# A change to a kernel

A Trainium2 kernel in Tile for eight cores. Each change is traced through the code before it is run; then its result is given, and at the end why.

## The inputs

From the reference program:

~~~python
D_MODEL = 1024
BATCH = 1
SEQ = 1024
DEPTH = 2
HEAD_DIM = 64
N_HEADS_A = 8
N_HEADS_B = 8
W_A = N_HEADS_A * HEAD_DIM
W_B = N_HEADS_B * HEAD_DIM
DILATED_PAIRS = ((128, 1), (512, 4), (2048, 16))
DSW_BLOCK = 64
GRID_W = 64
NA_ROWS = 8
NA_COLS = 16
NA_COL_BLOCK = 16
NA_COL_REGION = NA_COL_BLOCK + NA_COLS
N_HEADS_C = D_MODEL // (2 * HEAD_DIM)
DIFF_BLOCK = 128
D_FF = -(-8 * D_MODEL // (3 * 256)) * 256
RMS_EPS = 1e-6
SUBLN_EPS = 1e-5
kernel_name = "hybrid_dilated_natten_diffattn_encoder"
_drawn_inputs = setup_float32
def setup_float32(seed: int = 0) -> dict:
    key = jax.random.key(0)
    ks = jax.random.split(key, 24)
    f32 = jnp.float32
    def w(k, shape, fan_in):
        return jax.random.normal(k, shape, f32) * fan_in ** -0.5
    def gain(k, n):
        return 1.0 + 0.02 * jax.random.normal(k, (n,), f32)
    D = D_MODEL
    WC = N_HEADS_C * 2 * HEAD_DIM
    return {
        "x": jax.random.normal(ks[0], (BATCH, SEQ, D), f32),
        "a0_norm": gain(ks[1], D),
        "a0_w_in": w(ks[2], (D, 3 * W_A + 3 * W_B), D),
        "a0_w_out": w(ks[3], (W_A + W_B, D), W_A + W_B),
        "a0_rpb": 0.1 * jax.random.normal(ks[4], (N_HEADS_B, 2 * NA_ROWS - 1, 2 * NA_COLS - 1), f32),
        "f0_norm": gain(ks[5], D),
        "f0_w_gate": w(ks[6], (D, D_FF), D),
        "f0_w_up": w(ks[7], (D, D_FF), D),
        "f0_w_down": w(ks[8], (D_FF, D), D_FF),
        "a1_norm": gain(ks[9], D),
        "a1_w_qkv": w(ks[10], (D, 3 * WC), D),
        "a1_w_out": w(ks[11], (WC, D), WC),
        "a1_lam_q1": 0.1 * jax.random.normal(ks[12], (HEAD_DIM,), f32),
        "a1_lam_k1": 0.1 * jax.random.normal(ks[13], (HEAD_DIM,), f32),
        "a1_lam_q2": 0.1 * jax.random.normal(ks[14], (HEAD_DIM,), f32),
        "a1_lam_k2": 0.1 * jax.random.normal(ks[15], (HEAD_DIM,), f32),
        "a1_subln": gain(ks[16], 2 * HEAD_DIM),
        "f1_norm": gain(ks[17], D),
        "f1_w_gate": w(ks[18], (D, D_FF), D),
        "f1_w_up": w(ks[19], (D, D_FF), D),
        "f1_w_down": w(ks[20], (D_FF, D), D_FF),
        "final_norm": gain(ks[21], D),
    }
def setup_float32(seed=0):
    import zlib
    import numpy as np
    out = dict(_drawn_inputs(seed))
    spreads = {}
    factors = {'a0_norm': 5.161,
     'a0_rpb': 4.173,
     'f0_norm': 2.894,
     'a1_norm': 3.099,
     'a1_lam_q2': 200.0,
     'a1_subln': 26.054,
     'f1_norm': 14.59,
     'final_norm': 20.719}
    for name, (base, spread) in spreads.items():
        noise = np.random.default_rng([zlib.crc32(name.encode()), seed]).standard_normal(out[name].shape)
        drawn = base * np.exp(spread * noise) if base else spread * noise
        out[name] = __import__('jax').numpy.asarray(drawn.astype(out[name].dtype))
    for name, factor in factors.items():
        out[name] = (out[name] * factor).astype(out[name].dtype)
    return out
def setup_inputs():
    return {k: jnp.asarray(v).astype(jnp.bfloat16) for k, v in setup_float32(0).items()}
~~~

## The kernel

This version passes the check below.

~~~python
import math
from contextlib import ExitStack
import numpy as np
import concourse.bass as bass
from concourse import mybir
from concourse.kernels.custom_comms.mesh import tile_mesh_allgather_device, tile_mesh_alltoall_device
A = mybir.AluOpType
F = mybir.ActivationFunctionType
X = mybir.AxisListType.X
BF, F16, F32 = mybir.dt.bfloat16, mybir.dt.float16, mybir.dt.float32
GROUPS = [list(range(8))]
MESH = ("core_a", "core_b", "hbm")
NEG = -30000.0
WB = 12
OUTSTANDING = 3
LAM_INIT = 0.8 - 0.6 * math.exp(-0.3 * 1)
KT_RANGE = [(0, 3), (0, 3), (0, 4), (1, 5), (2, 6), (3, 7), (4, 7), (4, 7)]
def input_shard_spec():
    return {"a0_rpb": (MESH, None, None)}
def _strips():
    d = np.abs(np.arange(1920)[None, :] - 896 - np.arange(128)[:, None]).astype(np.float64)
    cnt = (d <= 64).astype(float) + ((d % 4 == 0) & (d <= 256)) + (d % 16 == 0)
    sa, sc = [], []
    for h in range(8):
        slope = 2.0 ** (-(h + 1))
        sa.append(np.where(cnt > 0, -slope * d + np.log(np.maximum(cnt, 1)), NEG))
        sc.append(-slope * d)
    return np.stack(sa).astype(np.float16), np.stack(sc).astype(np.float16)
def _masks():
    c = np.arange(64)
    wc = np.clip(c - 8, 0, 48)
    ok = (c[None, :] >= wc[:, None]) & (c[None, :] < wc[:, None] + 16)
    col = np.where(ok, 0.0, NEG)
    col = np.concatenate([col, col], 0)
    r2 = np.arange(128) // 64
    e = np.arange(5)[:, None, None] - 2
    dr = 2 * e + np.arange(2)[None, :, None] - r2[None, None, :]
    row = np.where((dr >= -4) & (dr <= 3), 0.0, NEG)
    row = np.broadcast_to(row.transpose(2, 0, 1)[:, :, :, None], (128, 5, 2, 64)).reshape(128, 640)
    return col.astype(np.float16), row.astype(np.float16)
def kernel(tc, ins, outs):
    nc = tc.nc
    sa_np, sc_np = _strips()
    col_np, row_np = _masks()
    c_sa = nc.inline_tensor(sa_np)
    c_sc = nc.inline_tensor(sc_np)
    c_col = nc.inline_tensor(col_np)
    c_row = nc.inline_tensor(row_np)
    c_id = nc.inline_tensor(np.eye(128, dtype=np.float16))
    consts = dict(sa=c_sa, sc=c_sc, col=c_col, row=c_row, id=c_id)
    ET = mybir.EngineType
    with ExitStack() as st:
        pools = (st.enter_context(tc.sbuf_pool(name="cst", bufs=1)), st.enter_context(tc.sbuf_pool(name="wp", bufs=1)),
                 st.enter_context(tc.sbuf_pool(name="act", bufs=1)), st.enter_context(tc.sbuf_pool(name="sc", bufs=2)),
                 st.enter_context(tc.psum_pool(name="ps", bufs=1)))
        with tc.manual_schedule(engines={ET.PE, ET.Activation, ET.DVE, ET.SP, ET.Pool}):
            _body(tc, ins, outs, consts, *pools)
def _body(tc, ins, outs, consts, cst, wp, ap, sp, ps):
    nc = tc.nc
    V, S, T, G = nc.vector, nc.scalar, nc.tensor, nc.gpsimd
    scratch = nc.dram_tensor("rpb_scratch", [64, 15 * 127], BF)
    pid = nc.sync.partition_id()
    def big(shape, dt, name):
        return ps.tile(shape, dt, name=name, tag="big", bufs=2)
    def small(shape, dt, name):
        return ps.tile(shape, dt, name=name, tag="small", bufs=4)
    stream = []
    gate = [None]
    def sync_dep(a, b):
        tc.add_manual_dep(a.ins, b.ins.name, mybir.DependencyInfo(mybir.DependencyClass.Sync, mybir.DependencyReason.DATA), reason="stream")
    def push(out, in_, chain=True):
        d = nc.sync.dma_start(out=out, in_=in_)
        if chain and len(stream) >= OUTSTANDING:
            sync_dep(d, stream[-OUTSTANDING])
        if gate[0] is not None:
            sync_dep(d, gate[0])
            gate[0] = None
        stream.append(d)
        return d
    def wtile(name, dt=BF, shape=(128, 8, 512)):
        return wp.tile(list(shape), dt, name=name, tag="w", bufs=WB)
    def load_cols(name, src, c0, n=512):
        t = wtile(name)
        for h in range(2):
            push(t[:, 4 * h:4 * h + 4, 0:n], src[h * 512:(h + 1) * 512, c0:c0 + n].rearrange("(k p) f -> p k f", p=128))
        return t
    def load_rows(name, src, r0, n=512):
        t = wtile(name)
        tv = t[:].rearrange("p (c h) f -> p c (h f)", c=4)
        for c in range(0, n // 128, 2):
            push(tv[:, c:c + 2, :], src[r0 + c * 128:r0 + (c + 2) * 128, :].rearrange("(c p) f -> p c f", p=128))
        return t
    ones = cst.tile([1, 1], F32, name="ones")
    G.memset(ones[:], 1.0)
    onesb = cst.tile([128, 1], BF, name="onesb")
    G.memset(onesb[:], 1.0)
    mhalf = cst.tile([128, 8], F32, name="mhalf")
    G.memset(mhalf[:], -0.5)
    warm = cst.tile([128, 512], BF, name="warm")
    V.memset(warm[:], 0.0)
    wps = small([128, 512], F32, "wps")
    def spin(t, n):
        for i in range(n):
            T.matmul(t[:, 0:512], lhsT=warm[:, 0:128], rhs=warm[:], start=True, stop=True)
    spin(wps, 6)
    idf = cst.tile([128, 128], F16, name="idf")
    S.dma_start(out=idf[:], in_=consts["id"][:, :])
    grow0 = cst.tile([8, 128], BF, name="grow0")
    S.dma_start(out=grow0[:], in_=ins["a0_norm"].rearrange("(k p) -> k p", p=128))
    act0 = cst.tile([1, 2], F32, name="act0")
    S.activation(act0[:, 0:1], ones[:], F.Exp)
    hT0 = [wtile(f"hT0{h}", F16, (128, 8, 8, 64)) for h in range(2)]
    class Gathers:
        def __init__(self, dsts):
            self.dsts, self.inc = dsts, {}
            self.cm = tc.collective(replica_groups=GROUPS, shared_outs=list(dsts), sems=len(dsts))
            self.cc = self.cm.__enter__()
        def send(self, i, src, pattern):
            with tc.spectator_scope("gather", notify=False):
                self.inc[i] = self.cc.remote_dma_broadcast_einops(self.dsts[i], src, remote_sem=self.cc.sems[i], repeat=pattern)
        def wait(self, i):
            with tc.spectator_scope("gather", notify=False):
                self.cc.wait_inc(self.cc.sems[i], self.inc[i], acquire=[self.dsts[i]])
        def close(self):
            self.cm.__exit__(None, None, None)
    ag0 = Gathers([t[:] for t in hT0])
    xown = ap.tile([128, 1024], BF, name="xown")
    for h in range(2):
        push(xown[h * 64:h * 64 + 64, :], ins["x"][0, bass.ds(pid * 64 + h * 512, 64), :], False)
    w0 = wtile("w0", BF, (128, 8, 6, 64))
    for j in (1, 0, 2):
        for hf in range(2):
            push(w0[:, :, 2 * j + hf, :],
                 ins["a0_w_in"][:, bass.ds(pid * 64 + (3 * hf + j) * 512, 64)].rearrange("(k p) f -> p k f", p=128), False)
    rp = sp.tile([64, 15, 127], BF, name="rp", tag="bB1")
    G.memset(rp[:], 0.0)
    rsrc = ins["a0_rpb"]
    G.dma_start(out=rp[:, :, 48:79], in_=bass.AP(rsrc[0].tensor, rsrc[0].offset, [[0, 64], [31, 15], [1, 31]]))
    push(scratch[:, :], rp[:].rearrange("p a b -> p (a b)"), False)
    def late_loads(after):
        gate[0] = after
        push(colm[:], consts["col"][:, :], False)
        push(rowm[:], consts["row"][:, :], False)
        for r2 in range(2):
            push(graw[r2 * 64:(r2 + 1) * 64], bass.AP(sten, 63 + (1 - r2) * 127, [[L - 1, 64], [127, 14], [1, 64]]), False)
        push(stripA[:], consts["sa"][bass.ds(pid, 1), :, :].rearrange("o p f -> (o p) f"), False)
        for i, n in enumerate(gnames):
            push(grow[8 * i:8 * i + 8, :], ins[n].rearrange("(k p) -> k p", p=128), False)
        push(grow[24:25, :], ins["a1_subln"][:].unsqueeze(0), False)
        for i, n in enumerate(("a1_lam_q1", "a1_lam_k1", "a1_lam_q2", "a1_lam_k2")):
            push(lamv[:, i, :], ins[n][:].unsqueeze(0).to_broadcast([128, 64]), False)
    stripA = cst.tile([128, 1920], F16, name="stripA")
    grow = cst.tile([25, 128], BF, name="grow")
    gnames = ("f0_norm", "a1_norm", "f1_norm")
    colm = cst.tile([128, 64], F16, name="colm")
    rowm = cst.tile([128, 640], F16, name="rowm")
    graw = cst.tile([128, 14, 64], BF, name="graw")
    L = 15 * 127
    sten = scratch[:, :].tensor
    lamv = cst.tile([128, 4, 64], BF, name="lamv")
    idb = cst.tile([128, 128], BF, name="idb")
    V.tensor_copy(idb[:], idf[:])
    id32 = cst.tile([128, 128], F32, name="id32")
    V.tensor_copy(id32[:], idf[:])
    pg0 = small([128, 8], BF, "pg0")
    T.transpose(pg0[:], grow0[:], idb[0:8, 0:8])
    gall = cst.tile([128, 33], F32, name="gall")
    gains = {n: gall[:, 8 * i:8 * i + 8] for i, n in enumerate(("a0_norm",) + gnames)}
    subl = cst.tile([128, 1], F32, name="subl")
    def rstd_of(ss, n, eps, tag, width=1):
        ms = sp.tile([128, width], F32, name=f"ms_{tag}")
        G.tensor_scalar(ms[:], ss, 1.0 / n, eps, A.mult, A.add)
        r = sp.tile([128, width], F32, name=f"rstd_{tag}")
        G.tensor_tensor(r[:], ms[:], mhalf[:, 0:width], A.pow)
        return r
    def a2a(src, shape, name, dt=F16):
        dst = ap.tile(shape, dt, name=name, tag=name[:-1])
        tile_mesh_alltoall_device(tc, dst[:], src[:], replica_groups=GROUPS)
        return dst
    x = ap.tile([128, 2, 8, 64], F32, name="x")
    class OutProj:
        def __init__(self, RY, wo, tag):
            self.RY, self.wo, self.first = RY, wo, None
            self.yp = small([128, 8, 64], F32, f"yp{tag}")
        def mm(self, m0, m1):
            for m in range(m0, m1):
                for r in range(8):
                    q = T.matmul(self.yp[:, m, :], lhsT=self.wo[m // 4][:, r, (m % 4) * 128:(m % 4) * 128 + 128], rhs=self.RY[:, r, :],
                                 start=(r == 0), stop=(r == 7))
                    self.first = self.first or q
    def add_half(yp, h, scale=1.0):
        V.scalar_tensor_tensor(x[:, h], yp, scale, x[:, h], A.mult, A.add)
    def make_hT(hT, h, pre):
        V.tensor_tensor(hT[:, :, h * 64:h * 64 + 64], x[:, h], gains[f"{pre}_norm"].unsqueeze(2).to_broadcast([128, 8, 64]), A.mult)
    def rstd_sq(src):
        sq = sp.tile([128, 8, 64], BF, name="sq")
        S.activation(sq[:], src, F.Square)
        return sq
    def rstd_half(src, tag, dup=1, psf=small):
        return rstd_ss(rstd_sq(src), tag, dup, psf)
    def rstd_ss(sq, tag, dup=1, psf=small):
        n = 64 * dup
        pr = psf([128, 8], F32, f"ssp{tag}")
        for k in range(8):
            for d in range(dup):
                T.matmul(pr[d * 64:d * 64 + 64, 0:1], lhsT=sq[:, k, :], rhs=onesb[:], start=(k == 0), stop=(k == 7))
        ms = sp.tile([128, 1], F32, name="msh")
        V.tensor_scalar(ms[0:n], pr[0:n, 0:1], 1.0 / 1024, 1e-6, A.mult, A.add)
        rs = sp.tile([128, 1], F32, name="rsh", bufs=4)
        G.tensor_tensor(rs[0:n], ms[0:n], mhalf[0:n, 0:1], A.pow)
        return rs
    def row_half(rs, rows, h, tag, scales, psf=small):
        pr = psf([128, 64], F32, f"rowp{tag}")
        T.matmul(pr[:], lhsT=rs[0:64, 0:1].to_broadcast([64, 128]), rhs=id32[0:64, 0:64], start=True, stop=True)
        for row, sc in zip(rows, scales):
            S.activation(row[:, h * 64:h * 64 + 64], pr[:], F.Copy, scale=sc)
    class Ffn:
        SIZES = [512] * 5 + [256]
        def __init__(self, pre, tag, pdt, pscale):
            self.pre, self.tag, self.pdt, self.pscale = pre, tag, pdt, pscale
            self.w = {}
            self.todo = [(k, j) for j in range(6) for k in "gud"]
            self.hT = ap.tile([128, 8, 128], F16, name=f"hTf{tag}", tag="hT", bufs=2)
            self.row = sp.tile([128, 128], F32, name=f"row{tag}", tag="row")
            self.rowu = self.row if pscale == 1.0 else sp.tile([128, 128], F32, name=f"rowu{tag}", tag="rowu", bufs=1)
            self.pr, self.ps, self.pend, self.yp, self.started = {}, {}, [], None, set()
        def load(self, n):
            for k, j in self.todo[:n]:
                sz, nm = self.SIZES[j], f"{self.pre}{k}{j}"
                if k == "d":
                    self.w[k, j] = load_rows(nm, ins[f"{self.pre}_w_down"], j * 512, sz)
                else:
                    self.w[k, j] = load_cols(nm, ins[f"{self.pre}_w_{'gate' if k == 'g' else 'up'}"], j * 512, sz)
            self.todo = self.todo[n:]
        def prep(self, h):
            make_hT(self.hT, h, self.pre)
        def rows(self, h, rs, psf=small):
            if self.pscale == 1.0:
                row_half(rs, [self.row], h, f"f{self.tag}{h}", [1.0], psf)
            else:
                row_half(rs, [self.row, self.rowu], h, f"f{self.tag}{h}", [1.0, 1.0 / self.pscale], psf)
        def geom(self, h):
            return (128, slice(0, 128)) if h is None else (64, slice(h * 64, h * 64 + 64))
        def mm(self, j, h=None):
            m = self.SIZES[j] // 128
            nt, ts = self.geom(h)
            self.ps[j, h] = []
            for k in "gu":
                p = small([128, 4, nt], F32, f"{k}{self.tag}{j}{h}")
                for c in range(m):
                    for kc in range(8):
                        T.matmul(p[:, c, :], lhsT=self.w[k, j][:, kc, c * 128:(c + 1) * 128], rhs=self.hT[:, kc, ts], start=(kc == 0), stop=(kc == 7))
                self.ps[j, h].append(p)
        def ev(self, j, h=None):
            m = self.SIZES[j] // 128
            nt, ts = self.geom(h)
            g, u = self.ps[j, h]
            t1 = sp.tile([128, 4, nt], F32, name="t1")
            V.tensor_tensor(t1[:, 0:m, :], g[:, 0:m, :], self.row[:, ts].unsqueeze(1).to_broadcast([128, m, nt]), A.mult)
            sg = sp.tile([128, 4, nt], F32, name="sg")
            S.activation(sg[:, 0:m, :], t1[:, 0:m, :], F.Silu)
            V.tensor_tensor(sg[:, 0:m, :], sg[:, 0:m, :], self.rowu[:, ts].unsqueeze(1).to_broadcast([128, m, nt]), A.mult)
            pr = sp.tile([128, 4, nt], self.pdt, name=f"pr{self.tag}", tag="pr", bufs=5)
            V.tensor_tensor(pr[:, 0:m, :], u[:, 0:m, :], sg[:, 0:m, :], A.mult)
            self.pr[j, h] = pr
            self.pend.append((j, h))
        def flush(self, n=1):
            for j, h in self.pend[:n]:
                self.down(j, h)
            self.pend = self.pend[n:]
        def unit(self, j, h=None):
            old = len(self.pend)
            self.mm(j, h)
            self.ev(j, h)
            if old:
                self.flush()
        def down(self, j, h=None):
            if self.yp is None:
                self.yp = big([128, 8, 128], F32, f"fy{self.tag}")
            m = self.SIZES[j] // 128
            ts = slice(0, 128) if h is None else slice(h * 64, h * 64 + 64)
            wdj = self.w["d", j][:].rearrange("p (c h) f -> p c (h f)", c=4)
            for c in range(m):
                for o in range(8):
                    st_ = o // 4 not in self.started
                    self.started.add(o // 4)
                    T.matmul(self.yp[:, o, ts], lhsT=wdj[:, c, o * 128:(o + 1) * 128], rhs=self.pr[j, h][:, c, :],
                             start=st_, stop=(j == 5 and c == m - 1), skip_group_check=True)
        def out(self, h):
            return self.yp[:, :, h * 64:h * 64 + 64]
    def second_half(f, op, pre):
        add_half(op.yp[:], 1)
        f.prep(1)
        f.mm(pre, 0)
        rs = rstd_half(x[:, 1], f"f{f.tag}1", psf=big)
        f.ev(pre, 0)
        f.mm(0, 1)
        f.rows(1, rs, big)
        f.ev(0, 1)
        f.load(18)
        f.flush()
        for j in range(1, pre + 1):
            f.unit(j, 1)
            f.flush()
    def enter_ffn(f, op, RY, wo):
        add_half(op.yp[:], 0)
        f.prep(0)
        sq = rstd_sq(x[:, 0])
        S.activation(act0[:, 0:1], ones[:], F.Silu)
        f.mm(0, 0)
        rs = rstd_ss(sq, f"f{f.tag}0", psf=big)
        op1 = OutProj(RY, wo, f"a{f.tag}1")
        op1.mm(0, 3)
        gate[0] = op1.first
        f.rows(0, rs, big)
        op1.mm(3, 8)
        f.ev(0, 0)
        second_half(f, op1, 1)
    QK0 = ap.tile([128, 2, 1024], F16, name="QK0", tag="RQ")
    xt = small([128, 8, 128], BF, "xt")
    for k in range(8):
        T.transpose(xt[:, k, :], xown[:, k * 128:(k + 1) * 128], idb[:])
    ss0 = sp.tile([128, 2], F32, name="ss0")
    junk = sp.tile([128, 1024], BF, name="sqjunk", tag="pA")
    S.activation(junk[:, 0:512], xown[:, 0:512], F.Square, accum_out=ss0[:, 0:1])
    V.tensor_tensor_reduce(junk[:, 512:1024], xown[:, 512:1024], xown[:, 512:1024], 1.0, 0.0, A.mult, A.add, ss0[:, 1:2])
    ms0 = sp.tile([128, 1], F32, name="ms0")
    V.tensor_scalar(ms0[:], ss0[:, 1:2], 1.0 / 1024, 1e-6, A.mult, A.add)
    V.scalar_tensor_tensor(ms0[:], ss0[:, 0:1], 1.0 / 1024, ms0[:], A.mult, A.add)
    V.tensor_copy(gall[:, 0:8], pg0[:])
    rs0 = sp.tile([128, 1], F32, name="rs0")
    G.tensor_tensor(rs0[:], ms0[:], mhalf[:, 0:1], A.pow)
    rowp0 = small([128, 128], F32, "rowp0")
    T.matmul(rowp0[:], lhsT=rs0[:, 0:1].to_broadcast([128, 128]), rhs=id32[:], start=True, stop=True)
    hg0 = [sp.tile([128, 8, 64], F32, name="hg") for h in range(2)]
    for h in range(2):
        V.tensor_tensor(hg0[h][:], xt[:, :, h * 64:h * 64 + 64], gains["a0_norm"].unsqueeze(2).to_broadcast([128, 8, 64]), A.mult)
    for h in range(2):
        hn = ap.tile([128, 8, 64], F16, name=f"hn0{h}", tag=f"hn{h}")
        q = V.tensor_tensor(hn[:], hg0[h][:], rowp0[:, h * 64:h * 64 + 64].unsqueeze(1).to_broadcast([128, 8, 64]), A.mult)
        ag0.send(h, hn[:], "R p k t -> S p k R t")
    late_loads(q)
    for h in range(2):
        ag0.wait(h)
    ag0.close()
    hT0 = [t[:].rearrange("p k r t -> p k (r t)") for t in hT0]
    for h in range(2):
        S.copy(x[:, h], xt[:, :, h * 64:h * 64 + 64])
    spin(wps, 13)
    def proj0(h, j):
        acc = small([128, 512], F32, f"qk0{h}{j}")
        for kc in range(8):
            q = T.matmul(acc[:], lhsT=w0[:, kc, 2 * j:2 * j + 2, :].rearrange("p a d -> p (a d)"), rhs=hT0[h][:, kc, :],
                         start=(kc == 0), stop=(kc == 7))
            if h == 1 and j == 1 and kc == 0:
                gate[0] = q
        if j:
            V.tensor_copy(QK0[:, j, h * 512:h * 512 + 256], acc[:, 0:256])
            S.copy(QK0[:, j, h * 512 + 256:h * 512 + 512], acc[:, 256:512])
        else:
            S.activation(QK0[:, j, h * 512:(h + 1) * 512], acc[:], F.Copy, scale=0.125)
    proj0(0, 1)
    proj0(0, 0)
    pg = small([128, 25], BF, "pg")
    T.transpose(pg[:], grow[:], idb[0:25, 0:25])
    gB = cst.tile([128, 896], F16, name="gB")
    V.tensor_tensor(gB[:].rearrange("p (j k) -> p j k", k=64), graw[:], colm[:].unsqueeze(1).to_broadcast([128, 14, 64]), A.add)
    gM = cst.tile([128, 640], F16, name="gM")
    V.tensor_tensor(gM[:], gB[:, 128:768], rowm[:], A.add)
    proj0(1, 1)
    V.tensor_copy(gall[:, 8:33], pg[:])
    V.tensor_scalar(subl[:], gall[:, 32:33], 1.0 - LAM_INIT, None, A.mult)
    wo0 = []
    for i in range(2):
        t = wtile(f"wo0{i}")
        for hf in range(2):
            push(t[hf * 64:hf * 64 + 64],
                 ins["a0_w_out"][hf * 512:(hf + 1) * 512, i * 512:(i + 1) * 512].rearrange("(r p) n -> p r n", p=64))
        wo0.append(t)
    f0 = Ffn("f0", 0, F16, 16.0)
    f0.load(10)
    V0 = ap.tile([128, 8, 128], F16, name="V0", tag="RV")
    YT = [ap.tile([128, 8, 64], F16, name=f"YT0{h}", tag=f"YT{h}") for h in range(2)]
    sAs, sBs, st2s, bAs, bBs, pAs, pBs, ys0 = ({} for _ in range(8))
    def s0A(b):
        sAs[b] = sA = big([128, 1024], F32, f"sA{b}")
        st2s[b] = sp.tile([128, 4], F32, name="st2", bufs=4)
        for half in range(2):
            T.matmul(sA[:, half * 512:(half + 1) * 512], lhsT=QK0[0:64, 0, b * 128:(b + 1) * 128],
                     rhs=QK0[0:64, 1, half * 512:(half + 1) * 512], start=True, stop=True)
    def s0B(b):
        lo, hi = KT_RANGE[b]
        sBs[b] = sB = big([128, 1024], F32, f"sB{b}")
        for half in range(2):
            k0 = lo + half * 4
            k1 = min(hi + 1, k0 + 4)
            if k1 > k0:
                T.matmul(sB[:, half * 512:half * 512 + (k1 - k0) * 128], lhsT=QK0[64:128, 0, b * 128:(b + 1) * 128],
                         rhs=QK0[64:128, 1, k0 * 128:k1 * 128], start=True, stop=True)
    def nkb(b):
        return KT_RANGE[b][1] - KT_RANGE[b][0] + 1
    def ttrA(b):
        bAs[b] = sp.tile([128, 1024], F32, name="bA")
        V.tensor_tensor_reduce(bAs[b][:], sAs[b][:], stripA[:, (7 - b) * 128:(7 - b) * 128 + 1024], -1.0, 3e38, A.add, A.min, st2s[b][:, 0:1])
    def ttrB(b):
        nk = nkb(b) * 128
        if 2 <= b <= 5:
            biasB = gM[:]
        else:
            e0 = KT_RANGE[b][0] - b + 3
            biasB = gB[:, e0 * 128:e0 * 128 + nk]
        bBs[b] = sp.tile([128, 1024], F32, name="bB", tag="bB1")
        V.tensor_tensor_reduce(bBs[b][:, 0:nk], sBs[b][:, 0:nk], biasB, -1.0, 3e38, A.add, A.min, st2s[b][:, 1:2])
    def expA(b):
        pAs[b] = sp.tile([128, 1024], F16, name="pA")
        S.activation(pAs[b][:], bAs[b][:], F.Exp, scale=-1.0, bias=st2s[b][:, 0:1], accum_out=st2s[b][:, 2:3])
    def expB(b):
        nk = nkb(b) * 128
        pBs[b] = sp.tile([128, 1024], F16, name="pB", tag="pB1")
        S.activation(pBs[b][:, 0:nk], bBs[b][:, 0:nk], F.Exp, scale=-1.0, bias=st2s[b][:, 1:2], accum_out=st2s[b][:, 3:4])
    s0A(0)
    s0B(0)
    ttrA(0)
    expA(0)
    ttrB(0)
    vps = []
    for h in range(2):
        vp = small([128, 4, 128], F32, f"vp0{h}")
        vps.append(vp)
        for t in range(4):
            for kc in range(8):
                T.matmul(vp[:, t, :], lhsT=hT0[h][:, kc, t * 128:t * 128 + 128],
                         rhs=w0[:, kc, 4:6, :].rearrange("p a d -> p (a d)"), start=(kc == 0), stop=(kc == 7))
        if h == 0:
            s0A(1)
    s0B(1)
    V.tensor_copy(V0[:, 0:4, :], vps[0][:])
    RY0, os0 = {}, {}
    def fin0(b):
        rl = sp.tile([128, 2], F32, name="rl", bufs=3)
        V.reciprocal(rl[:], st2s[b][:, 2:4])
        ys0[b] = y = sp.tile([128, 128], F16, name="y")
        V.tensor_tensor(y[:].rearrange("p (h d) -> p h d", h=2), os0[b][:].rearrange("p (h d) -> p h d", h=2),
                        rl[:].unsqueeze(2).to_broadcast([128, 2, 64]), A.mult)
    for b in range(8):
        lo, nb = KT_RANGE[b][0], nkb(b)
        expB(b)
        if b == 0:
            S.copy(V0[:, 4:8, :], vps[1][:])
        if b < 7:
            ttrA(b + 1)
            expA(b + 1)
        if b > 0:
            fin0(b - 1)
        ptA = small([128, 8, 128], F16, f"ptA{b}")
        for k in range(8):
            T.transpose(ptA[:, k, :], pAs[b][:, k * 128:(k + 1) * 128], idf[:])
        pT = sp.tile([128, 13, 128], F16, name="pT")
        V.tensor_copy(pT[:, 0:8, :], ptA[:])
        if b == 7:
            op = OutProj(RY0[0], wo0, "a00")
            op.mm(0, 3)
        ptB = small([128, 1024], F16, f"ptB{b}")
        for k in range(nb):
            T.transpose(ptB[:, k * 128:(k + 1) * 128], pBs[b][:, k * 128:(k + 1) * 128], idf[:])
        if b > 0:
            T.transpose(ptB[:, 640:768], ys0[b - 1][:], idf[:])
        S.copy(pT[:, 8:8 + nb, :], ptB[:, 0:nb * 128].rearrange("p (k q) -> p k q", q=128))
        if b > 0:
            c = (b - 1) % 4
            S.copy(YT[(b - 1) // 4][:, 2 * c:2 * c + 2, :], ptB[:, 640:768].rearrange("p (r t) -> p r t", r=2))
            if c == 3:
                RY0[0] = a2a(YT[0], [128, 8, 64], "RY00")
        if b < 7:
            ttrB(b + 1)
        if b < 6:
            s0A(b + 2)
        if b == 1:
            proj0(1, 0)
        if b == 7:
            op.mm(3, 6)
        os0[b] = o = small([128, 128], F32, f"o0{b}")
        for k in range(8):
            T.matmul(o[:, 0:64], lhsT=pT[:, k, :], rhs=V0[:, k, 0:64], start=(k == 0), stop=(k == 7))
        for k in range(nb):
            T.matmul(o[:, 64:128], lhsT=pT[:, 8 + k, :], rhs=V0[:, lo + k, 64:128], start=(k == 0), stop=(k == nb - 1))
        if b < 6:
            s0B(b + 2)
    op.mm(6, 8)
    fin0(7)
    yt = small([128, 128], F16, "yt7")
    T.transpose(yt[:], ys0[7][:], idf[:])
    S.copy(YT[1][:, 6:8, :], yt[:].rearrange("p (r t) -> p r t", r=2))
    RY0[1] = a2a(YT[1], [128, 8, 64], "RY10")
    enter_ffn(f0, op, RY0[1], wo0)
    w1 = wtile("w1", BF, (128, 8, 3, 128))
    for i in range(3):
        push(w1[:, :, i, :], ins["a1_w_qkv"][:, bass.ds(pid * 128 + i * 1024, 128)].rearrange("(k p) f -> p k f", p=128))
    stripC = cst.tile([128, 1920], F16, name="stripC")
    push(stripC[:], consts["sc"][bass.ds(pid, 1), :, :].rearrange("o p f -> (o p) f"))
    gfin = cst.tile([128, 512], BF, name="gfin")
    for h in range(2):
        push(gfin[h * 64:h * 64 + 64, :], ins["final_norm"][h * 512:(h + 1) * 512].unsqueeze(0).to_broadcast([64, 512]))
    wo1 = [load_cols(f"wo1{i}", ins["a1_w_out"], i * 512) for i in range(2)]
    f1 = Ffn("f1", 1, BF, 1.0)
    QK1 = ap.tile([128, 2, 1024], F16, name="QK1", tag="RQ")
    RV = ap.tile([128, 8, 128], F16, name="RV1", tag="RV")
    hA = [wtile(f"hA{h}", F16, (128, 8, 8, 64)) for h in range(2)]
    def norm_gather(h, psf):
        add_half(f0.out(h), h, 16.0)
        hg = sp.tile([128, 8, 64], F32, name="hg")
        V.tensor_tensor(hg[:], x[:, h], gains["a1_norm"].unsqueeze(2).to_broadcast([128, 8, 64]), A.mult)
        sq = rstd_sq(x[:, h])
        yield
        rs = rstd_ss(sq, f"a1{h}", psf=psf)
        yield
        row = sp.tile([128, 64], F32, name="row1")
        row_half(rs, [row], 0, f"a1{h}", [1.0], psf)
        hn = ap.tile([128, 8, 64], F16, name=f"hn{h}", tag=f"hn{h}")
        V.tensor_tensor(hn[:], hg[:], row[:].unsqueeze(1).to_broadcast([128, 8, 64]), A.mult)
        ag1.send(h, hn[:], "R p k t -> S p k R t")
        ag1.wait(h)
        yield
    def qk1(h, j):
        al = hA[h][:].rearrange("p k r t -> p k (r t)")
        acc = small([128, 512], F32, f"qk1{h}{j}")
        for kc in range(8):
            q = T.matmul(acc[:], lhsT=w1[:, kc, j, :], rhs=al[:, kc, :], start=(kc == 0), stop=(kc == 7))
            if h == 1 and j == 1 and kc == 0:
                gate[0] = q
            if kc % 2:
                yield
        c0 = h * 512
        if j:
            V.tensor_copy(QK1[:, j, c0:c0 + 256], acc[:, 0:256])
            S.copy(QK1[:, j, c0 + 256:c0 + 512], acc[:, 256:512])
        else:
            S.activation(QK1[:, j, c0:c0 + 512], acc[:], F.Copy, scale=0.125)
    def step(gen, n=9):
        for _ in range(n):
            if next(gen, 1):
                return
    def v1(h):
        al = hA[h][:].rearrange("p k r t -> p k (r t)")
        vp = small([128, 4, 128], F32, f"vp1{h}")
        for t in range(4):
            for kc in range(8):
                T.matmul(vp[:, t, :], lhsT=al[:, kc, t * 128:(t + 1) * 128], rhs=w1[:, kc, 2, :], start=(kc == 0), stop=(kc == 7))
        if h:
            V.tensor_copy(RV[:, 4 * h:4 * h + 4, :], vp[:])
        else:
            S.copy(RV[:, 4 * h:4 * h + 4, :], vp[:])
    for u in ((2, 0), (3, 0), (4, 0), (5, 0), (2, 1)):
        f0.unit(*u)
    lsum = cst.tile([128, 2], F32, name="lsum")
    ljunk = cst.tile([128, 64], F32, name="ljunk")
    for i in range(2):
        V.tensor_tensor_reduce(ljunk[:], lamv[:, 2 * i, :], lamv[:, 2 * i + 1, :], 1.0, 0.0, A.mult, A.add, lsum[:, i:i + 1])
    ag1 = Gathers([t[:] for t in hA])
    n0 = norm_gather(0, big)
    next(n0)
    f0.mm(3, 1)
    next(n0)
    f0.ev(3, 1)
    f0.flush()
    next(n0)
    f0.unit(4, 1)
    f0.unit(5, 1)
    f0.flush()
    lexp = cst.tile([128, 2], F32, name="lexp")
    S.activation(lexp[:], lsum[:], F.Exp)
    n1 = norm_gather(1, big)
    next(n1)
    k0, q0 = qk1(0, 1), qk1(0, 0)
    step(k0, 3)
    next(n1)
    step(k0)
    step(q0, 2)
    next(n1)
    step(q0)
    ag1.close()
    nlam = cst.tile([128, 1], F32, name="nlam")
    V.scalar_tensor_tensor(nlam[:], lexp[:, 1:2], -LAM_INIT, lexp[:, 0:1], A.add, A.subtract)
    idl = cst.tile([128, 128], F32, name="idl")
    V.tensor_scalar(idl[:], idf[:], nlam[:], None, A.mult)
    v1(0)
    spin(big([128, 512], F32, "spin1"), 4)
    step(qk1(1, 1))
    f1.load(9)
    YT1 = [ap.tile([128, 8, 64], F16, name=f"YT1{h}", tag=f"YT{h}") for h in range(2)]
    ss1, st1, bb1, pp1, os1, y1, aTs, nl0 = ({} for _ in range(8))
    def s1(*todo):
        for b, i in todo:
            if i == 0:
                ss1[b], bb1[b], pp1[b] = {}, {}, {}
                st1[b] = sp.tile([128, 4], F32, name="st2", bufs=4)
            ss1[b][i] = big([128, 1024], F32, f"s1{b}{i}")
        for b, i in todo:
            for half in range(2):
                T.matmul(ss1[b][i][:, half * 512:(half + 1) * 512], lhsT=QK1[i * 64:i * 64 + 64, 0, b * 128:(b + 1) * 128],
                         rhs=QK1[i * 64:i * 64 + 64, 1, half * 512:(half + 1) * 512], start=True, stop=True)
    def ttr1(b, i):
        bb1[b][i] = sp.tile([128, 1024], F32, name=f"b1{i}", tag=("bA", "bB1")[i])
        V.tensor_tensor_reduce(bb1[b][i][:], ss1[b][i][:],
                               stripC[:, (7 - b) * 128:(7 - b) * 128 + 1024], -1.0, 3e38, A.add, A.min, st1[b][:, i:i + 1])
    def exp1(b, i):
        pp1[b][i] = sp.tile([128, 1024], F16, name=f"p1{i}", tag=("pA", "pB1")[i])
        S.activation(pp1[b][i][:], bb1[b][i][:], F.Exp, scale=-1.0, bias=st1[b][:, i:i + 1], accum_out=st1[b][:, 2 + i:3 + i])
    def part1(b):
        ats = [small([128, 4, 128], F32, f"at{b}{h}") for h in range(2)]
        for h in range(2):
            for k in range(4):
                kk = h * 4 + k
                T.matmul(ats[h][:, k, :], lhsT=pp1[b][0][:, kk * 128:(kk + 1) * 128], rhs=idf[:], start=(k == 0), stop=False, skip_group_check=True)
        return ats
    def part2(b, ats, D):
        for h in (1, 0):
            for k in range(4):
                kk = h * 4 + k
                T.matmul(ats[h][:, k, :], lhsT=pp1[b][1][:, kk * 128:(kk + 1) * 128], rhs=D[:], start=False, stop=(k == 3), skip_group_check=True)
        aTs[b] = aT = sp.tile([128, 8, 128], BF, name="aT", tag="pT")
        V.tensor_copy(aT[:, 4:8, :], ats[1][:])
        S.copy(aT[:, 0:4, :], ats[0][:])
    def pv1(b):
        ot = small([128, 256], F32, f"o1{b}")
        for k in range(8):
            T.matmul(ot[:, 0:128], lhsT=aTs[b][:, k, :], rhs=RV[:, k, :], start=(k == 0), stop=(k == 7))
        os1[b] = ot
        yj = sp.tile([128, 128], F32, name="yj")
        yss[b] = sp.tile([128, 1], F32, name="yss")
        S.activation(yj[:], ot[:, 0:128], F.Square, accum_out=yss[b][:])
    def norm1(b, E):
        ms = sp.tile([128, 1], F32, name="yms")
        E.tensor_scalar(ms[:], yss[b][:], 1.0 / 128, nl0[b][:], A.mult, A.add)
        yr[b] = sp.tile([128, 1], F32, name="yr", bufs=3)
        G.tensor_tensor(yr[b][:], ms[:], mhalf[:, 0:1], A.pow)
    def y1s(b):
        y1[b] = sp.tile([128, 128], F16, name="y1", bufs=4)
        V.tensor_scalar(y1[b][:], os1[b][:, 0:128], yr[b][:], None, A.mult)
    def ytr(b, t):
        v = t.bitcast(F16)
        for i in range(2):
            T.transpose(v[:, i * 128:(i + 1) * 128], y1[b + i][:], idf[:])
        c, h = b % 4, b // 4
        S.activation(YT1[h][:, 2 * c:2 * c + 4, :], v.rearrange("p (r t) -> p r t", r=4), F.Copy, scale=subl[:])
    yss, yr = {}, {}
    s1((0, 0))
    ttr1(0, 0)
    exp1(0, 0)
    s1((0, 1))
    ttr1(0, 1)
    exp1(0, 1)
    s1((1, 0))
    RY1 = {}
    for b in range(8):
        ats = part1(b)
        if b < 7:
            ttr1(b + 1, 0)
            exp1(b + 1, 0)
        D = sp.tile([128, 128], BF, name="D")
        rl = sp.tile([128, 1], F32, name="rl1", bufs=3)
        V.reciprocal(rl[:], st1[b][:, 3:4])
        G.tensor_scalar(D[:], idl[:], st1[b][:, 2:3], rl[:], A.mult, A.mult)
        nl0[b] = sp.tile([128, 1], F32, name="nl0", bufs=3)
        G.tensor_scalar(nl0[b][:], st1[b][:, 2:3], st1[b][:, 2:3], 1e-5, A.mult, A.mult)
        if b > 1:
            y1s(b - 2)
        if b < 7:
            s1((b + 1, 1))
        if b > 0:
            pv1(b - 1)
        if b < 6:
            s1((b + 2, 0))
        if b == 0:
            step(qk1(1, 0))
            v1(1)
        if b == 7:
            op = OutProj(RY1[0], wo1, "a10")
            op.mm(0, 4)
        if b < 7:
            ttr1(b + 1, 1)
        part2(b, ats, D)
        if b < 7:
            exp1(b + 1, 1)
        if b > 2 and b % 2:
            ytr(b - 3, os1[b - 1][:, 128:256])
            if b == 5:
                RY1[0] = a2a(YT1[0], [128, 8, 64], "RY01")
        if b > 0:
            norm1(b - 1, G)
    op.mm(4, 6)
    pv1(7)
    op.mm(6, 8)
    y1s(6)
    norm1(7, V)
    y1s(7)
    ytr(6, os1[7][:, 128:256])
    RY1[1] = a2a(YT1[1], [128, 8, 64], "RY11")
    enter_ffn(f1, op, RY1[1], wo1)
    ov = outs[0][0].rearrange("(h r t) (g f) -> h g t r f", h=2, r=8, g=2)
    def final(h, fill, fill2):
        xb = sp.tile([128, 8, 64], BF, name="xb")
        V.tensor_tensor(xb[:], f1.out(h), x[:, h], A.add)
        fill()
        rs = rstd_half(xb[:], f"fin{h}", 2, big)
        pt = small([128, 4, 128], BF, f"fin{h}")
        for k in range(8):
            T.transpose(pt[(k // 4) * 64:(k // 4) * 64 + 64, k % 4, :], xb[:, k, :], idb[:])
        fill2()
        of = sp.tile([128, 2, 256], BF, name="of")
        every = wtile(f"every{h}")
        ev = every[:].rearrange("p (q a) f -> p q (a f)", q=2).rearrange("p q (r f) -> p q r f", r=8)
        ag = Gathers([ev[:, q] for q in range(2)])
        for q in range(2):
            V.scalar_tensor_tensor(of[:, q, :], pt[:].rearrange("p c f -> p (c f)")[:, q * 256:(q + 1) * 256], rs[:], gfin[:, q * 256:(q + 1) * 256], A.mult, A.mult)
            ag.send(q, of[:, q, :], "R p f -> S p R f")
        for q in range(2):
            ag.wait(q)
        ag.close()
        for q in range(2):
            for g in range(2):
                nc.sync.dma_start(out=ov[h, g][:, :, q * 256:(q + 1) * 256], in_=ev[g * 64:g * 64 + 64, q])
    def fill():
        f1.ev(3, 1)
        f1.flush()
    for u in ((2, 0), (3, 0), (4, 0), (5, 0), (2, 1)):
        f1.unit(*u)
    final(0, lambda: f1.mm(3, 1), fill)
    f1.unit(4, 1)
    f1.unit(5, 1)
    f1.flush()
    final(1, lambda: None, lambda: None)
~~~

## The check

Each version is built for the chip and then run in the instruction-level simulator with its race detector on. The run must end, and the outputs must be finite and agree with the reference within bounds. A version can fail by a data race, a semaphore race, a deadlock, NaN or inf, wrong values, a read of memory that it has not written, or a refusal by the build. The simulator fills memory that was never written with NaN and refuses most reads of bytes that still belong to an earlier tile. Tile gives a tile its slot at its first write; tiles of one tag take their slots in the order in which the code first writes them, while other ready work may be reordered; a deadlock over slots is found when the kernel is built.

## Change 1, to the kernel above

~~~diff
--- before.py
+++ after.py
@@ -303,7 +303,6 @@
             f.unit(j, 1)
             f.flush()
     def enter_ffn(f, op, RY, wo):
-        add_half(op.yp[:], 0)
         f.prep(0)
         sq = rstd_sq(x[:, 0])
         S.activation(act0[:, 0:1], ones[:], F.Silu)
@@ -347,27 +346,42 @@
     for h in range(2):
         S.copy(x[:, h], xt[:, :, h * 64:h * 64 + 64])
     spin(wps, 13)
+    def projk(h, w, src, dst, tag):
+        for c in range(2):
+            acc = small([128, 256], F32, f"pk{tag}{h}{c}")
+            for kc in range(8):
+                q = T.matmul(acc[:], lhsT=w(kc), rhs=src[:, kc, c * 256:(c + 1) * 256], start=(kc == 0), stop=(kc == 7))
+                if h == 1 and c == 0 and kc == 0:
+                    gate[0] = q
+                if kc % 4 == 3:
+                    yield
+            o = dst[:, h * 512 + c * 256:h * 512 + c * 256 + 256]
+            if c:
+                S.copy(o, acc[:])
+            else:
+                V.tensor_copy(o, acc[:])
+    def projq(h, w, src, dst, tag):
+        acc = small([128, 512], F32, f"pq{tag}{h}")
+        for kc in range(8):
+            T.matmul(acc[:], lhsT=w(kc), rhs=src[:, kc, :], start=(kc == 0), stop=(kc == 7))
+            if kc % 2:
+                yield
+        S.activation(dst[:, h * 512:(h + 1) * 512], acc[:], F.Copy, scale=0.125)
+    def step(gen, n=9):
+        for _ in range(n):
+            if next(gen, 1):
+                return
     def proj0(h, j):
-        acc = small([128, 512], F32, f"qk0{h}{j}")
-        for kc in range(8):
-            q = T.matmul(acc[:], lhsT=w0[:, kc, 2 * j:2 * j + 2, :].rearrange("p a d -> p (a d)"), rhs=hT0[h][:, kc, :],
-                         start=(kc == 0), stop=(kc == 7))
-            if h == 1 and j == 1 and kc == 0:
-                gate[0] = q
-        if j:
-            V.tensor_copy(QK0[:, j, h * 512:h * 512 + 256], acc[:, 0:256])
-            S.copy(QK0[:, j, h * 512 + 256:h * 512 + 512], acc[:, 256:512])
-        else:
-            S.activation(QK0[:, j, h * 512:(h + 1) * 512], acc[:], F.Copy, scale=0.125)
-    proj0(0, 1)
-    proj0(0, 0)
+        return (projk if j else projq)(h, lambda kc: w0[:, kc, 2 * j:2 * j + 2, :].rearrange("p a d -> p (a d)"), hT0[h], QK0[:, j, :], "0")
+    step(proj0(0, 1))
+    step(proj0(0, 0))
     pg = small([128, 25], BF, "pg")
     T.transpose(pg[:], grow[:], idb[0:25, 0:25])
     gB = cst.tile([128, 896], F16, name="gB")
     V.tensor_tensor(gB[:].rearrange("p (j k) -> p j k", k=64), graw[:], colm[:].unsqueeze(1).to_broadcast([128, 14, 64]), A.add)
     gM = cst.tile([128, 640], F16, name="gM")
     V.tensor_tensor(gM[:], gB[:, 128:768], rowm[:], A.add)
-    proj0(1, 1)
+    step(proj0(1, 1))
     V.tensor_copy(gall[:, 8:33], pg[:])
     V.tensor_scalar(subl[:], gall[:, 32:33], 1.0 - LAM_INIT, None, A.mult)
     wo0 = []
@@ -476,7 +490,7 @@
         if b < 6:
             s0A(b + 2)
         if b == 1:
-            proj0(1, 0)
+            step(proj0(1, 0))
         if b == 7:
             op.mm(3, 6)
         os0[b] = o = small([128, 128], F32, f"o0{b}")
@@ -488,6 +502,7 @@
             s0B(b + 2)
     op.mm(6, 8)
     fin0(7)
+    add_half(op.yp[:], 0)
     yt = small([128, 128], F16, "yt7")
     T.transpose(yt[:], ys0[7][:], idf[:])
     S.copy(YT[1][:, 6:8, :], yt[:].rearrange("p (r t) -> p r t", r=2))
@@ -522,34 +537,16 @@
         ag1.wait(h)
         yield
     def qk1(h, j):
-        al = hA[h][:].rearrange("p k r t -> p k (r t)")
-        acc = small([128, 512], F32, f"qk1{h}{j}")
-        for kc in range(8):
-            q = T.matmul(acc[:], lhsT=w1[:, kc, j, :], rhs=al[:, kc, :], start=(kc == 0), stop=(kc == 7))
-            if h == 1 and j == 1 and kc == 0:
-                gate[0] = q
-            if kc % 2:
-                yield
-        c0 = h * 512
-        if j:
-            V.tensor_copy(QK1[:, j, c0:c0 + 256], acc[:, 0:256])
-            S.copy(QK1[:, j, c0 + 256:c0 + 512], acc[:, 256:512])
-        else:
-            S.activation(QK1[:, j, c0:c0 + 512], acc[:], F.Copy, scale=0.125)
-    def step(gen, n=9):
-        for _ in range(n):
-            if next(gen, 1):
-                return
+        return (projk if j else projq)(h, lambda kc: w1[:, kc, j, :], hA[h][:].rearrange("p k r t -> p k (r t)"), QK1[:, j, :], "1")
     def v1(h):
         al = hA[h][:].rearrange("p k r t -> p k (r t)")
         vp = small([128, 4, 128], F32, f"vp1{h}")
         for t in range(4):
             for kc in range(8):
                 T.matmul(vp[:, t, :], lhsT=al[:, kc, t * 128:(t + 1) * 128], rhs=w1[:, kc, 2, :], start=(kc == 0), stop=(kc == 7))
-        if h:
-            V.tensor_copy(RV[:, 4 * h:4 * h + 4, :], vp[:])
-        else:
-            S.copy(RV[:, 4 * h:4 * h + 4, :], vp[:])
+            if t < 3:
+                yield
+        S.copy(RV[:, 4 * h:4 * h + 4, :], vp[:])
     for u in ((2, 0), (3, 0), (4, 0), (5, 0), (2, 1)):
         f0.unit(*u)
     lsum = cst.tile([128, 2], F32, name="lsum")
@@ -583,7 +580,7 @@
     V.scalar_tensor_tensor(nlam[:], lexp[:, 1:2], -LAM_INIT, lexp[:, 0:1], A.add, A.subtract)
     idl = cst.tile([128, 128], F32, name="idl")
     V.tensor_scalar(idl[:], idf[:], nlam[:], None, A.mult)
-    v1(0)
+    step(v1(0))
     spin(big([128, 512], F32, "spin1"), 4)
     step(qk1(1, 1))
     f1.load(9)
@@ -650,10 +647,16 @@
     s1((0, 1))
     ttr1(0, 1)
     exp1(0, 1)
+    va, qa = v1(1), qk1(1, 0)
+    step(va, 2)
     s1((1, 0))
+    step(va)
     RY1 = {}
     for b in range(8):
         ats = part1(b)
+        if b == 7:
+            op = OutProj(RY1[0], wo1, "a10")
+            op.mm(0, 4)
         if b < 7:
             ttr1(b + 1, 0)
             exp1(b + 1, 0)
@@ -669,17 +672,13 @@
             s1((b + 1, 1))
         if b > 0:
             pv1(b - 1)
-        if b < 6:
-            s1((b + 2, 0))
-        if b == 0:
-            step(qk1(1, 0))
-            v1(1)
-        if b == 7:
-            op = OutProj(RY1[0], wo1, "a10")
-            op.mm(0, 4)
+        if b < 2:
+            step(qa, 2)
         if b < 7:
             ttr1(b + 1, 1)
         part2(b, ats, D)
+        if b < 6:
+            s1((b + 2, 0))
         if b < 7:
             exp1(b + 1, 1)
         if b > 2 and b % 2:
@@ -691,8 +690,10 @@
     op.mm(4, 6)
     pv1(7)
     op.mm(6, 8)
+    spin(big([128, 512], F32, "spin2"), 4)
     y1s(6)
     norm1(7, V)
+    add_half(op.yp[:], 0)
     y1s(7)
     ytr(6, os1[7][:, 128:256])
     RY1[1] = a2a(YT1[1], [128, 8, 64], "RY11")
~~~

### Trace

1. The hunks in order.
 a. `enter_ffn` loses `add_half(op.yp[:], 0)`, which updates `x[:, 0]` from a "small" PSUM tile.
 b. `projk`, `projq` and `step` are added as shared generators. `projk` takes two [128, 256] "small" tiles, `projq` one [128, 512]. `proj0` becomes a generator call, stepped at four places.
 c. `add_half(op.yp[:], 0)` reappears after `fin0(7)`.
 d. `qk1` delegates to `projk`/`projq`. `v1` becomes a generator with yields after t = 0, 1, 2 and always copies to `RV` on ScalarE.
 e. `step(v1(0))` replaces the call.
 f. Before the b loop of the second attention: `va, qa = v1(1), qk1(1, 0)`, with `step(va, 2)`, `s1((1, 0))`, `step(va)`.
 g. In the loop: `op.mm(0, 4)` moves up behind `part1`, `step(qa, 2)` runs for b < 2, and `s1((b + 2, 0))` moves behind `part2`.
 h. After the loop: `spin` on a "big" tile, and `add_half(op.yp[:], 0)` after `norm1(7, V)`.

2. Hunks a, c, h: is `x[:, 0]` still updated exactly once before `f.prep(0)`? For f0, `op.mm(6, 8)` finishes yp, then `add_half` is issued on VectorE, then `enter_ffn` runs `f.prep(0)` on VectorE reading `x[:, 0]`. For f1 the order is the same, through `norm1(7, V)`, `add_half`, `y1s(7)`. Both calls to `enter_ffn` have their own moved line, and Tile records the read-after-write on x. `add_half` is a method-free local function defined before both places. One addition per block: closed.

3. Hunk b, the generators driven to the end. `step` calls `next(gen, 1)`; a bare `yield` returns None, which is falsy, so the loop goes on, and exhaustion returns 1. `projk` yields when `kc % 4 == 3`, at kc = 3 and 7, for c = 0 and 1: four yields. The copy for c = 0 runs on the third `next`, the copy for c = 1 on the fifth. `step(proj0(0, 1))` has n = 9, so all five are made. `projq` yields when `kc % 2`, at kc = 1, 3, 5, 7: four yields, and its `S.activation` runs only on the fifth `next`. `step(proj0(0, 0))` and `step(proj0(1, 0))` have nine available. QK0 is written in full: columns 0:256, 256:512, 512:768, 768:1024 of plane 1, and both halves of plane 0.

4. Operands of the new copies. VectorE and ScalarE read fp32 PSUM and write F16 SBUF, which the Trainium skill's PSUM page permits to both engines. A [128, 256] fp32 tile is 1 KiB per partition, inside one 2 KiB bank, and each matmul group has its own tile with `start` at kc 0. Two open groups in different banks do not clear each other's bits, since the PSUM page limits the zero region to one bank. Closed.

5. "small" slots early on, four of them, in first-write order: wps, pg0, xt, rowp0, then pk00 c0, pk00 c1, pq00, pg, pk01 c0, pk01 c1, vp00, vp01. pk00 c0 needs a slot after wps, whose last writes are `spin(wps, 13)`, issued earlier. pk00 c1 needs pg0, read by the `gall[:, 0:8]` copy earlier. pq00 needs xt, whose last readers are the `S.copy(x[:, h], ...)` lines, earlier. pg needs rowp0, read by the hn multiplies, earlier. pk01 c0 and c1 need pk00's two, both copied earlier. vp00 needs pq00 and vp01 needs pg, which is copied to `gall[:, 8:33]` before. No cycle.

6. The first-half gathers: k0 = `qk1(0, 1)`. `step(k0, 3)` covers c = 0, its copy and half of c = 1; `step(k0)` finishes. q0: `step(q0, 2)` covers kc 0..3, and the later `step(q0)` makes the remaining three nexts, the last being exhaustion after the activation. `step(qk1(1, 1))` finishes with n = 9. QK1 plane 1 is full and plane 0 has columns 0:512.

7. va: `step(va, 2)` runs t = 0 and 1, and `step(va)` runs t = 2, 3, then the `S.copy` to `RV[:, 4:8, :]`. `pv1(0)` reads RV in trip b = 1, later. RV is complete.

8. qa = `qk1(1, 0)`, which is `projq` with h = 1. Trip b = 0: `step(qa, 2)` makes two nexts, stopping after kc = 1 and kc = 3. Trip b = 1: two more, stopping after kc = 5 and kc = 7. Trips 2 to 7 fail `if b < 2`. Total nexts: four; the generator is parked at the yield after kc = 7. Does any other line resume it? The name `qa` occurs only at its creation and in `step(qa, 2)`; the removed lines included the old `step(qk1(1, 0))`. So `S.activation(dst[:, h * 512:(h + 1) * 512], acc[:], F.Copy, scale=0.125)` is never issued for h = 1, and `QK1[:, 0, 512:1024]` has no writer. The accumulator is finished and then nobody reads it.

9. Who reads those columns? `s1` uses `lhsT=QK1[i * 64:i * 64 + 64, 0, b * 128:(b + 1) * 128]`. For b = 0..3 the columns end at 512, written by q0. For b = 4 they are 512:640. `s1((4, 0))` is issued in trip b = 2, and `s1((4, 1))` in trip b = 3. QK1 has tag "RQ" in a pool with bufs=1, shared with QK0, so these bytes of the slot are the old QK0 queries, belonging to the earlier tile. The check refuses a read of such bytes, so finite stale values would not even get to be compared.

10. Could an earlier build deadlock pre-empt this? Second-half "small" order: pk11 c0, pk11 c1, vp11, at00, at01, pq11, at10, at11, o10, at20, at21, o11. pq11's last access is the kc = 7 matmul in trip 1; at20 comes in trip 2, after it. at10 follows vp11's copy; at11 follows at00's copy in `part2(0)`; o10 follows at01's. In trip 7 the order is at70, at71, yp, o16: yp follows at61's copy in `part2(6)`, and o16 follows o15, read by `y1s(5)`, issued earlier in trip 7. No cycle.

11. "big" order stays (0,0), (0,1), (1,0), (1,1), (2,0). `s1((b + 2, 0))` needs the slot of (b+1, 0), whose `ttr1(b + 1, 0)` is issued before in the same trip. "spin2" needs the slot of (7, 0), read in trip 6. Closed.

12. Weighing: slots, the moved additions and the other generators hold. The one fault is certain on every schedule: the fifth `next` on qa is missing, so the query half for blocks 4 to 7 is never written. The forecast is a refused read of another tile's bytes at `s1((4, 0))`.

Verdict before the run: it reads memory that it has not written, or goes out of bounds (chance of passing: 3 in 100).

### Result

The version read memory that it had not written, or went out of bounds.

~~~text
concourse.bass_interp.WorkerFailure: Worker process crashed during simulation: 1 (exit code 1), 2 (exit code 1), 3 (exit code 1), 4 (exit code 1), 5 (exit code 1), 6 (exit code 1), 7 (exit code 1), 8 (exit code 1)
Worker 1 raised RuntimeError: Attempt to read data for sbuf tensor QK1_1446 (id: 157) accessed memory that's potentially conflicting with
- QK0_173 (line 318, id: 29)
(The other workers' errors are in this exception's `raised`, and on stderr.)
~~~

## Trying a fix

Steps 8 and 9 found this fault. `QK1_1446` is read at `s1((4, 0))`, where plane 0's unwritten columns 512:640 still hold `QK0_173`'s bytes. The fifth `next` on `qa` must come in trip 1, before trip 2's `s1((4, 0))`.

~~~diff
--- before.py
+++ after.py
@@ -674,5 +674,5 @@
             pv1(b - 1)
         if b < 2:
-            step(qa, 2)
+            step(qa, 3)
         if b < 7:
             ttr1(b + 1, 1)
~~~

Trip 0 stops after kc = 5; trip 1 passes kc = 7 and issues the activation into columns 512:1024 of plane 0, before trip 2's `s1((4, 0))`. That activation follows only `exp1(2, 0)` and the square of `o10`, neither of which needs `at20`, so `pq11` frees its slot without a cycle. No tile is added. What remains is a fault that the early crash hid in later code. Chance of passing: 92 in 100.

The patched version passed the check.

The run confirms that giving `qa` its fifth `next` cures the fault; the patched version was not run on a chip. The matmuls of kc = 4 and 5 move into trip 0, so the even split is given up; `step(qa, 2)` in trip 0 and `step(qa)` in trip 1 would keep it. "must come in trip 1" is false: trip 0 would do. "follows only `exp1(2, 0)`" and the square holds for ScalarE within trip 1.

## Why change 1 failed

A generator runs the code behind its last yield only on the call that exhausts it; that comes from the code. That most reads of an earlier tile's bytes are refused comes from the check's statement. No instruction is named in the message, so the matmul of `s1((4, 0))` is the likely reader. Before the change, `step(qk1(1, 0))` ran the generator whole in trip 0.

A chip's results would be wrong too (not run): by the code, blocks 4 to 7 would use layer 0's queries and give wrong values.

The trace in hindsight. The forecast was right, and by the true cause. Steps 8 and 9 decided it, and the patched version bears them out.

One side statement is false. Step 1: "`projk`, `projq` and `step` are added as shared generators"; `step` holds no `yield` and is a plain function. Nothing rested on it.

Recounted and holding: the `next` counts of steps 3 and 6, and the slot orders of steps 5, 10 and 11. The simulation began, so the doubt about a slot deadlock at build is settled. The pass of the patched version shows that the crash hid no second fault that the check can find, and no step rested on left-out lines.

To carry over. When a whole call becomes a generator stepped in parts, count the `next` calls against the yields plus one, since code after the last yield runs only on the call that exhausts it. Then find the first read of what that code writes.
